# A change to a kernel

A Trainium2 kernel in raw Bass. Each change is traced through the code before it is run; then its result is given, and at the end why.

## The inputs

From the reference program:

~~~python
D_MODEL = 1024
BATCH = 1
SEQ = 512
DEPTH = 1
DEC_BATCH = 8
DEC_SEQ = 1
PAST_LEN = 4096
PAGE_SIZE = 128
MIX_WIDTH = D_MODEL
LRU_WIDTH = MIX_WIDTH // 2
LRU_HEADS = 8
LRU_HEAD_DIM = LRU_WIDTH // LRU_HEADS
CONV_WIDTH = 4
LRU_C = 8.0
MLA_WIDTH = MIX_WIDTH - LRU_WIDTH
MLA_HEADS = 8
QK_NOPE_DIM = 64
QK_ROPE_DIM = 32
QK_HEAD_DIM = QK_NOPE_DIM + QK_ROPE_DIM
V_HEAD_DIM = MLA_WIDTH // MLA_HEADS
Q_LORA_RANK = 256
KV_LORA_RANK = 128
ROPE_THETA = 10000.0
ATTN_SCALE = QK_HEAD_DIM ** -0.5
D_FF = 2816
FFN_CONV_WIDTH = 3
Q_BLOCK = 128
EPS = 1e-6
IN_COLS = 2 * LRU_WIDTH + Q_LORA_RANK + KV_LORA_RANK + QK_ROPE_DIM
IN_SPLITS = (LRU_WIDTH, 2 * LRU_WIDTH, 2 * LRU_WIDTH + Q_LORA_RANK,
             2 * LRU_WIDTH + Q_LORA_RANK + KV_LORA_RANK)
kernel_name = 'hymba_rglru_mla_convffn_adaln_step'
~~~

## The kernel

This version passes the check below. Parts that the changes do not touch are left out, as marked.

~~~python
import math
from contextlib import ExitStack
import concourse.bass as bass
from concourse import mybir
F32 = mybir.dt.float32
FR = mybir.dt.float32r
I32 = mybir.dt.int32
ALU = mybir.AluOpType
ACT = mybir.ActivationFunctionType
AX = mybir.AxisListType
RMAX = bass.bass_isa.ReduceOp.max
P = 128
D = 1024
KT = D // P
NP, NS = 512, 8
T = NP + NS
H = T // 2
# ... lines 18 to 21 left out
QK = NOPE + ROPE
# ... lines 23 to 26 left out
FT = FF // P
# ... lines 28 to 98 left out
class Steps:
    def __init__(self, eng, sem):
        self.eng, self.sem, self.n, self.base = eng, sem, 0, 0
# ... lines 102 to 109 left out
    def enter(self, i, per):
        self.start, self.base, self.n, self.per = self.n, self.n + i * per, 0, per
    def leave(self, laps):
        assert self.n == self.per, (self.n, self.per)
        self.n, self.base = self.start + laps * self.per, 0
# ... lines 115 to 144 left out
J_NQ, J_NKV, J_QS, J_GR, J_WT, J_QST, J_QA, J_SPREAD, J_NLRU = [J_IN[name] for name in ("nq", "nkv", "qs", "gr", "wt", "qst", "qa", "spread", "nlru")]
# ... lines 146 to 190 left out
def up_job(n):
    slot = (n + 1) % 4
    return slot + 4 * (BY_MLP[slot] + n // 4)
DOWN0 = 2 * FT
J_FT = up_job(DOWN0 + 2)
J_DOWN = [up_job(DOWN0 + m + (m >= 2)) for m in range(KT)]
J_Y = [up_job(DOWN0 + KT + n) for n in (1, 2, 3, 5)]
J_YL, J_YS = up_job(DOWN0 + KT + 4), up_job(DOWN0 + KT + 6)
XW = T + 12
XH = XW // 2
def build(nc, t):
    with ExitStack() as ctx:
        def sb(name, shape, dt=F32):
            return ctx.enter_context(nc.sbuf_tensor(name, shape, dt))
        def parts_at(name, shape, at):
            size = 4 * math.prod(shape[1:])
            return [nc.alloc_sbuf_tensor_at(f"{name}_{part}", shape, FR, offset=at + n * size) for n, part in enumerate(("high", "low"))]
# ... lines 208 to 213 stand in the diff
        xT = sb("xT", [P, KT, T])
        h_at = -(-nc.sbuf_base // 32) * 32
        hT = sb("hT", [P, KT, T])
        sq_at = -(-nc.sbuf_base // 32) * 32
        sq = sb("sq", [P, KT, T])
        rs = sb("rs", [P, T])
        modT = sb("modT", [P, 48, 9])
# ... lines 221 to 223 left out
        d8 = sb("d8", [P, KT, NS])
# ... lines 225 to 229 left out
        rw_at = -(-nc.sbuf_base // 32) * 32
        RW = sb("RW", [P, 12288])
        rb_at = -(-nc.sbuf_base // 32) * 32
        RB = sb("RB", [P, RB_SIZE])
# ... lines 234 to 240 left out
        x_tok = RB[:, 0:4 * D].rearrange("p (a d) -> p a d", a=4)
        xs_tok = RB[0:NS, 4 * D:5 * D]
        c_tok = RB[0:9, 5 * D:6 * D]
# ... lines 244 to 328 left out
        woH, woL = parts_at("output_weights", [P, 2, KT, P], rw_at + 4 * 8192)
        first_at = [rw_at + 4 * n for n in (4224, 5248, 6272)]
        woH0, woH1, woL0 = [nc.alloc_sbuf_tensor_at(f"first_output_weights{n}", [P, KT, P], FR, offset=at) for n, at in enumerate(first_at)]
        woL1 = nc.alloc_sbuf_tensor_at("first_output_weights3", [P, KT, P], FR, offset=sq_at + 4 * 3120)
# ... lines 333 to 339 left out
        sb("hidden_tail", [P, max(8, (rb_at + 4 * 2 * FT * T - nc.sbuf_base) // 4)])
        hH, hL = parts_at("normed", [P, KT, T], h_at)
        actH, actL = parts_at("hidden", [P, FT, T], rb_at)
        xH0 = nc.alloc_sbuf_tensor_at("gained_high", [P, KT - 1, XW], FR, offset=h_at)
        xH1 = nc.alloc_sbuf_tensor_at("gained_high_last", [P, 1, XW], FR, offset=rb_at + 4 * 7280)
        xL0 = nc.alloc_sbuf_tensor_at("gained_low", [P, KT, XW], FR, offset=rb_at + 4 * (RB_SIZE - KT * XW))
# ... lines 346 to 351 left out
        h1L = nc.alloc_sbuf_tensor_at("input_low", [P, KT, T], FR, offset=rw_at + 4 * 4096)
        wiH, wiL = parts_at("input_weights", [P, 2, KT, P], behind_at)
        assert nc.sbuf_base >= behind_at + 4 * 4 * KT * P
        wup = RW[:, 0:4096].rearrange("p (c k n) -> p c k n", c=2, k=2 * KT)
        wuH, wuL = parts_at("up_weights", [P, 2 * KT, P], rw_at + 4 * 4096)
# ... lines 357 to 362 stand in the diff
        GE = RW[:, 8192 + 4 * UW + 2 * T:8192 + 4 * UW + 3 * T]
        fs_tok = RB[0:4 * FT, 7816:7816 + NS * P].rearrange("p (b c) -> p b c", b=NS)
        y_tok = [RB[:, D * n:D * n + D] for n in range(5)]
        y_last = RB[:, 0:4 * D].rearrange("p (n d) -> p n d", n=4)[:, :, D - P:D]
        ft_tok = sq[0:4 * FT, :, :].rearrange("p k n -> p (k n)")[:, 1536:1536 + 5 * P]
        assert 2 * FT * P <= KT * T + 1536
        ps = [ctx.enter_context(nc.psum_tensor(f"ps{i}", [P, 2, 512], F32)) for i in range(4)]
        psum_full = [sem(f"psum_full{i}") for i in range(4)]
        psum_free = [sem(f"psum_free{i}") for i in range(4)]
        def halves(j, rows=(0, P)):
            return ps[j % 4][rows[0]:rows[1], :, 0:H]
        def flat(j):
            return ps[j % 4][:, :, :].rearrange("p a b -> p (a b)")
# ... lines 376 to 392 left out
        s_out = sem("outputs_stored")
# ... lines 394 to 435 left out
        s_krk = sem("rope_key_rows_set")
        s_msk = sem("scores_masked")
        s_sm = sem("decode_score_steps")
        s_d8 = sem("decode_residual_scaled")
        s_pads = sem("conv_pads_cleared")
# ... lines 441 to 446 stand in the diff
        s_srs = sem("samples_mixed_rstd_done")
        s_smix = sem("samples_mixed_done")
        s_smhi = sem("samples_mixed_high")
        s_smlo = sem("samples_mixed_low")
        s_xhi = sem("gained_high")
# ... lines 452 to 456 left out
        s_whi = sem("mlp_weights_high")
        s_wlo = sem("mlp_weights_low")
# ... lines 459 to 478 left out
        s_x2 = sem("x2_done")
# ... lines 480 to 494 left out
        def full(eng, j, lap=0):
            eng.wait_ge(psum_full[j % 4], j // 4 + 1 + lap)
        def claim(eng, j, lap=0):
            if j // 4 >= 1 or not isinstance(lap, int):
                eng.wait_ge(psum_free[j % 4], j // 4 + lap)
        def free_value(j, lap=0):
            return j // 4 + 1 + lap
# ... lines 502 to 528 left out
        def _(sp):
# ... lines 530 to 535 left out
            def modulation(c, slot, done):
                n, q = c // 4, c % 4
                sp.dma_start(ring[:, slot, :, :], wa[:, 2 * q:2 * q + 2, D * MOD_BLOCK[n]:D * MOD_BLOCK[n] + D]).then_inc(done, 16)
# ... lines 539 to 548 left out
            def x_half(h):
                sp.dma_start(x_tok[:, :, D // 2 * h:D // 2 * h + D // 2], x3[:, :, D // 2 * h:D // 2 * h + D // 2]).then_inc(s_x[h], 16)
# ... lines 551 to 585 left out
            sp.dma_start(t["o_lru_conv_s"][0, :, 0:2, :], t["state_lru_conv"][0, :, 1:3, :]).then_inc(s_out, 16)
            sp.dma_start(t["o_ffn_conv_s"][0, :, 0:1, :], t["state_ffn_conv"][0, :, 1:2, :]).then_inc(s_out, 16)
            for a in range(5):
                sp.wait_ge(psum_free[(J_LOUT[a]) % 4], free_value(J_LOUT[a]))
            sp.dma_start(t["o_kv_p"].rearrange("l b (a p) d -> p (l b a) d", p=P), otok[:, 0:4, 0:KV]).then_inc(s_out, 16)
            sp.dma_start(t["o_kr_p"].rearrange("l b (a p) d -> p (l b a) d", p=P), otok[:, 0:4, KV:KV + ROPE]).then_inc(s_out, 16)
            sp.dma_start(t["o_kv_s"].rearrange("l b s d -> (l b s) d"), otok[0:NS, 4, 0:KV]).then_inc(s_out, 16)
            sp.dma_start(t["o_kr_s"].rearrange("l b s d -> (l b s) d"), otok[0:NS, 4, KV:KV + ROPE]).then_inc(s_out, 16)
            for a in range(5, 7):
                sp.wait_ge(psum_free[(J_LOUT[a]) % 4], free_value(J_LOUT[a]))
            sp.dma_start(t["o_lru_h_p"].rearrange("l b w -> (l b) w"), lout[0:1, 0, :]).then_inc(s_out, 16)
            sp.dma_start(t["o_lru_h_s"].rearrange("l b w -> (l b) w"), lout[1:9, 0, :]).then_inc(s_out, 16)
            sp.dma_start(t["o_lru_conv_p"].rearrange("l b r w -> (l b r) w"), lout[0:3, 1, :]).then_inc(s_out, 16)
            sp.dma_start(t["o_lru_conv_s"][0, :, 2, :], lout[3:11, 1, :]).then_inc(s_out, 16)
# ... lines 600 to 619 left out
            with sp.Fori(1, FT // 2) as i:
                for e in range(2):
                    sp.wait_ge(s_wlo, 4 * i + 2 * e - 2)
                    up_weights(e, bass.ds(2 * P * i + P * e, P))
            def last_rows():
                sp.wait_ge(psum_free[J_FT % 4], free_value(J_FT))
# ... lines 626 to 629 left out
            for m in range(KT):
                if m == 1:
                    full(sp, up_job(2 * FT - 1))
                else:
                    sp.wait_ge(s_wlo, 2 * FT + 3 * max(m - 1, 0))
                sp.dma_start(wdn[:, m % 2, :, :], wd[:, :, P * m:P * m + P]).then_inc(s_wdn[m % 2], 16)
                if m == 5:
                    last_rows()
# ... lines 638 to 649 stand in the diff
            def add_squares(first, n, squares, added):
                for k in range(1, n):
                    pool.wait_ge(s_sq, squares + k + 1)
                    if k > 1:
                        pool.wait_ge(s_nsum, added + k - 1)
                    nc.gpsimd.tensor_tensor(sq[:, first, :], sq[:, first, :], sq[:, first + k, :], ALU.add).then_inc(s_nsum, 1)
# ... lines 656 to 665 left out
            def fetch(dst, src, rows, done):
                nc.gpsimd.indirect_dma_start(dst.rearrange("p c d -> p (c d)"), None, src, bass.IndirectOffsetOnAxis(ap=rows, axis=0)).then_inc(done, 16)
# ... lines 668 to 689 left out
            def recurrent_low(k):
                if k == 0:
                    pool.wait_ge(s_out, 16 * 10)
# ... lines 693 to 734 left out
            with pool.Fori(0, FT // 2) as i:
                for e in range(2):
                    for g in range(2):
                        pool.wait_ge(psum_free[(up_job(2 * e + g)) % 4], free_value(up_job(2 * e + g), i))
                        nc.gpsimd.tensor_copy(UT[:, :, bass.ds(FT * g + 2 * i + e, 1)], UU[e][:, g, NP:UW].unsqueeze(2)).then_inc(s_ut, 1)
        @block.tensor
        def _(pe):
            mm = nc.tensor.matmul
            def tr(out, in_, n):
                return nc.tensor.transpose(out, in_, ident[0:n, 0:n])
            def both(j, lhsT, src, start, stop, rows=(0, P), lap=0):
                for h in range(2):
                    last = mm(ps[j % 4][rows[0]:rows[1], h, 0:H], lhsT, src[:, h * H:(h + 1) * H], start=start, stop=stop)
                return last
# ... lines 749 to 756 left out
            last.then_inc(psum_full[J_C % 4], 1)
            def turn_x(k):
# ... lines 759 to 764 left out
                tr(flat(j)[:, NP:T], xs_tok[:, P * k:P * k + P], NS).then_inc(psum_full[j % 4], 1)
            def mod_chunk(n, q, arrived):
# ... lines 767 to 775 left out
                last.then_inc(s_ada_used if q < 3 else psum_full[j % 4], 1)
            def later_chunk(c):
                mod_chunk(2 + c // 4, c % 4, (s_ada2[c % 2], 16 * (c // 2 + 1)))
            def mod_columns(n):
                j = J_COL[n]
                claim(pe, j)
                pe.wait_ge(psum_free[J_ROW[n] % 4], free_value(J_ROW[n]))
                for m in range(2):
                    last = tr(flat(j)[:, P * m:P * m + P], rows_of(n)[:, P * m:P * m + P], P)
                last.then_inc(psum_full[j % 4], 1)
            def norm_sum(j, n, base, first=0):
# ... lines 787 to 790 left out
                last.then_inc(psum_full[j % 4], 1)
            def added_sum(j, tile, nth):
                claim(pe, j)
                pe.wait_ge(s_nsum, nth)
                both(j, ones, sq[:, tile, :], True, True).then_inc(psum_full[j % 4], 1)
            def first_chunk(n, q):
                mod_chunk(n, q, (s_ada[q], 16 * (n + 1)))
            pe.wait_ge(psum_free[J_C % 4], free_value(J_C))
# ... lines 799 to 807 left out
            tr(flat(J_PAR)[:, 0:NROWS], par_rows[0:NROWS, 0, :], NROWS).then_inc(psum_full[J_PAR % 4], 1)
            claim(pe, J_FPAR)
            tr(flat(J_FPAR)[:, 0:88], par_rows[0:88, 1, :], 88)
            tr(flat(J_FPAR)[:, 88:176], par_rows[0:88, 2, :], 88).then_inc(psum_full[J_FPAR % 4], 1)
# ... lines 812 to 816 left out
            last.then_inc(psum_full[J_STATE % 4], 1)
# ... lines 818 to 820 left out
            both(J_N1, ones, sq[:, 0, :], True, True).then_inc(psum_full[J_N1 % 4], 1)
# ... lines 822 to 829 left out
            def three(j, wH, wL, m, srcH, srcL, k, first, final):
                for n, (w, src) in enumerate(((wH, srcH), (wH, srcL), (wL, srcH))):
                    last = both(j, w[:, m, :], src[:, k, :], first and n == 0, final and n == 2)
                return last
            def w_in(n):
# ... lines 835 to 844 left out
                last.then_inc(psum_full[j % 4], 1)
# ... lines 846 to 853 left out
            for g in range(2):
                for k in range(LT):
# ... lines 856 to 858 left out
                    both(j, BD[:, g, k, :], XC[:, k, :], True, True).then_inc(psum_full[j % 4], 1)
# ... lines 860 to 862 left out
            mm(flat(J_GR)[:, 0:ROPE], ones[NOPE:QK, :], gdiag, start=True, stop=True).then_inc(psum_full[J_GR % 4], 1)
# ... lines 864 to 867 left out
            last.then_inc(psum_full[J_WT % 4], 1)
# ... lines 869 to 883 left out
            both(j, C("blk", QK, R)[:, NOPE:QK], sq[NOPE:QK, 3, :], True, True, R).then_inc(psum_full[j % 4], 1)
# ... lines 885 to 887 left out
            def queries(a):
# ... lines 889 to 894 left out
                last.then_inc(psum_full[j % 4], 1)
            def keys_and_values(a):
# ... lines 897 to 899 left out
                mm(flat(j)[:, 512:1024], kvT[:, P * a:P * a + P], wv, start=True, stop=True).then_inc(psum_full[j % 4], 1)
# ... lines 901 to 907 left out
            last.then_inc(psum_full[J_QS % 4], 1)
# ... lines 909 to 911 left out
            both(j, C("perm", QK, R)[:, NOPE:QK], krT[NOPE:QK, :], True, True, R).then_inc(psum_full[j % 4], 1)
# ... lines 913 to 930 left out
            last.then_inc(psum_full[J_QST % 4], 1)
            def stored_rows(a):
# ... lines 933 to 936 left out
                mm(flat(j)[0:n, KV:KV + ROPE], krT[NOPE:QK, P * a:P * a + n], C("ident", QK, R)[:, NOPE:QK],
                   start=True, stop=True).then_inc(psum_full[j % 4], 1)
            def stored_columns(n, src, c0, w):
# ... lines 940 to 943 left out
                last.then_inc(psum_full[j % 4], 1)
# ... lines 945 to 947 left out
            pe.wait_ge(psum_free[J_WT % 4], free_value(J_WT))
            for h in range(HEADS):
                last = mm(flat(J_QA)[:, NS * h:NS * h + NS], keyT[0:NOPE, P * h:P * h + P], gq8[:, h, :], start=True, stop=True)
            last.then_inc(psum_full[J_QA % 4], 1)
            keys_and_values(3)
            claim(pe, J_SPREAD)
            mm(flat(J_SPREAD)[:, 0:NS * HEADS], C("spread", P, R), QRS[NOPE:QK, :, :], start=True, stop=True).then_inc(psum_full[J_SPREAD % 4], 1)
# ... lines 955 to 961 left out
            both(J_NLRU, ones, lru_sq[:, 0, :], True, True).then_inc(psum_full[J_NLRU % 4], 1)
# ... lines 963 to 1027 left out
            def new_token_keys():
                bclaim("nk", 0)
                mm(bank("nk")[0:NS, :], kvT[:, NP:T], wkn[:, :], start=True, stop=True).then_inc(is_full("nk"), 1)
            def turn_max(u):
                bclaim("mt", u)
                pe.wait_ge(s_mx, u)
                tr(bank("mt")[0:HEADS, 0:P], mx[(u - 1) % 2], P).then_inc(is_full("mt"), 1)
            def spread_max(u):
                bclaim("mb", u)
                pe.wait_ge(s_am, u)
                mm(bank("mb")[:, 0:HEADS], ones[0:HEADS, :], dmax, start=True, stop=True).then_inc(is_full("mb"), 1)
# ... lines 1039 to 1049 left out
            def transposes(u, g):
# ... lines 1051 to 1059 left out
                tr(kflat(j)[:, 512:512 + P], kr_[e][:, 4 * g:4 * g + 4, :].rearrange("p c d -> p (c d)"), P).then_inc(key_full[j % 3], 1)
# ... lines 1061 to 1113 left out
            def out_products(m, k):
# ... lines 1115 to 1117 left out
                if k == KT - 1:
                    last.then_inc(psum_full[j % 4], 1)
# ... lines 1120 to 1145 left out
            mm(ps[J_NMP % 4][:, 0, :], ones, mix_sum, start=True, stop=True).then_inc(psum_full[J_NMP % 4], 1)
# ... lines 1147 to 1164 left out
            last.then_inc(psum_full[j % 4], 1)
# ... lines 1166 to 1170 left out
            last.then_inc(psum_full[J_NMLA % 4], 1)
# ... lines 1172 to 1186 left out
            for m in range(4, KT):
                if m == 6:
# ... lines 1189 to 1193 left out
                    last.then_inc(psum_full[J_FST % 4], 1)
# ... lines 1195 to 1198 left out
            def up_products(e, g, k):
                last = three(up_job(2 * e + g), wuH, wuL, KT * g + k, hH, hL, k, k == 0, k == KT - 1)
                if k == KT - 1:
                    last.then_inc(psum_full[up_job(2 * e + g) % 4], 1)
            def up_start(e, g, i):
                claim(pe, up_job(2 * e + g), i)
                pe.wait_ge(s_wlo, 4 * i + 2 * e + g + 1)
            def first_products(e, g, k):
# ... lines 1207 to 1211 left out
                if k == KT - 1:
                    last.then_inc(psum_full[j % 4], 1)
                return last
            for e in range(2):
                for g in range(2):
                    up_start(e, g, 0)
                    for k in range(KT):
# ... lines 1219 to 1225 left out
                        if (e, g, k) == (0, 0, 2):
                            claim(pe, J_N2)
                            pe.wait_ge(s_nsum, KT - 2)
                            both(J_N2, ones, sq[:, 0, :], True, False)
                        if (e, g, k) == (0, 0, 4):
                            pe.wait_ge(s_sq, 2 * KT + 8)
                            both(J_N2, ones, sq[:, KT - 1, :], False, True).then_inc(psum_full[J_N2 % 4], 1)
# ... lines 1233 to 1237 left out
                            pe.wait_ge(s_hlo, KT + k + 1)
                        up_products(e, g, k)
            with pe.Fori(2, FT // 2) as i:
                for e in range(2):
                    for g in range(2):
# ... lines 1243 to 1248 stand in the diff
                    j = J_Y[n]
                    claim(pe, j)
# ... lines 1251 to 1257 stand in the diff
                    for n, (a, b) in enumerate(PIECES):
                        if k == a:
# ... lines 1260 to 1268 stand in the diff
                    claim(pe, J_FT)
# ... lines 1270 to 1282 stand in the diff
        def _(act):
            A = nc.scalar.activation
            st = Steps(act, s_act)
            epsc = small[:, 0:1]
            def rstd(j, width, rows=(0, P), lap=0, dst=None):
                full(act, j, lap)
                dst = rs[rows[0]:rows[1], :] if dst is None else dst
                A(two(dst), halves(j, rows), ACT.Ln, bias=epsc[rows[0]:rows[1], :], scale=1.0 / width).then_inc(psum_free[j % 4], 1)
                act.wait_ge(psum_free[j % 4], free_value(j, lap))
# ... lines 1292 to 1299 left out
            for k in range(KT):
                j = J_XT[k]
                act.wait_ge(psum_free[j % 4], free_value(j))
                A(sq[:, k, :], xT[:, k, :], ACT.Square).then_inc(s_sq, 1)
            def in_high(n):
# ... lines 1305 to 1307 left out
                A(wiH[:, n % 2, :, :], RA[:, n % 3, :, :], ACT.Copy).then_inc(s_wihi, 1)
            rstd(J_N1, D).then_inc(s_rs, 1)
            in_high(0)
            act.wait_ge(s_shift, 1)
            for k in range(KT):
                act.wait_ge(s_hp, k + 1)
                A(hH[:, k, 0:NP], h1[:, k, 0:NP], ACT.Identity, bias=modT[:, k, 0:1]).then_inc(s_h, 1)
# ... lines 1315 to 1320 left out
            def latent(m, dst):
# ... lines 1322 to 1324 left out
                A(two(dst), halves(j, rows), ACT.Copy).then_inc(psum_free[j % 4], 1)
                act.wait_ge(psum_free[j % 4], free_value(j))
# ... lines 1327 to 1337 left out
            for k in range(LT):
                act.wait_ge(psum_free[(J_GATE[k]) % 4], free_value(J_GATE[k]))
            full(act, J_WT)
            A(keyT[0:NOPE, :], flat(J_WT)[0:NOPE, :], ACT.Copy).then_inc(psum_free[J_WT % 4], 1)
# ... lines 1342 to 1358 left out
            def gate_branch(k):
                j = J_WIN[LT + k]
                full(act, j)
                A(two(GG[:, k, :]), halves(j), ACT.Copy).then_inc(psum_free[j % 4], 1)
# ... lines 1363 to 1388 left out
            def key_squares(a):
                prep_squares(J_KV[a], key_sq[a % 2], 512)
                A(vtok[:, a, :], flat(J_KV[a])[:, 512:1024], ACT.Copy).then_inc(s_vtok, 1)
# ... lines 1392 to 1395 left out
            for k in range(LT):
                act.wait_ge(psum_free[J_WIN[LT + k] % 4], free_value(J_WIN[LT + k]))
            A(GG[:, :, :], GG[:, :, :], ACT.Gelu_apprx_tanh).then_inc(s_g, 1)
            nc.scalar.preload_act_table_set("natural_log_exp_and_others")
            def stored_rows(a):
# ... lines 1401 to 1405 left out
                A(otok[0:n, a, :], flat(j)[0:n, 0:KV + ROPE], ACT.Copy).then_inc(psum_free[j % 4], 1)
            def stored_columns(n, w):
                j = J_LOUT[5 + n]
                full(act, j)
                A(lout[0:w, n, :], flat(j)[0:w, 0:LW], ACT.Copy).then_inc(psum_free[j % 4], 1)
# ... lines 1411 to 1438 left out
            def latents(u, g):
# ... lines 1440 to 1442 left out
                A(turned[:, r, :], kflat(j)[:, 0:5 * P], ACT.Copy).then_inc(s_tT, 1)
                A(latH[:, r, :], kflat(j)[:, 0:4 * P], ACT.Copy).then_inc(key_free[j % 3], 1)
# ... lines 1445 to 1459 left out
            def mixed(u):
# ... lines 1461 to 1465 left out
                A(out[:, 1:3, :], halves_of[VD:2 * VD], ACT.Copy).then_inc(is_free("mix"), 1)
            def unit(u):
                for g in range(NG):
# ... lines 1469 to 1472 left out
                    for n in range(GT[g]):
# ... lines 1474 to 1482 left out
                        A(snd[u % 2][:, HEADS * c:HEADS * c + HEADS].rearrange("p (g h) -> p g h", g=2),
                          kslot(j)[:, :, 4 * NOPE:KWW], ACT.Copy).then_inc(key_free[j % 3], 1)
# ... lines 1485 to 1512 left out
            def recurrent_high(k):
                act.wait_ge(s_mix, LT)
                A(mixed_high[k], hT[:, k, :], ACT.Copy).then_inc(s_rhi, 1)
            def first_high(m):
                bfull(act, "pv", NS - 1)
                act.wait_ge(s_wo[m], 16)
                A(wo_high[m], woR[m], ACT.Copy).then_inc(s_wfhi, 1)
# ... lines 1520 to 1528 left out
            def out_high(m):
# ... lines 1530 to 1532 left out
                A(wo_high[m], woR[m % 3], ACT.Copy).then_inc(s_wohi, 1)
            full(act, J_NMP)
            rsp = rs[:, 0:NP]
            A(rsp, ps[J_NMP % 4][:, 0, :], ACT.Ln, bias=epsc, scale=1.0 / LW).then_inc(psum_free[J_NMP % 4], 1)
            act.wait_ge(psum_free[J_NMP % 4], free_value(J_NMP))
            A(rsp, rsp, ACT.Exp, scale=-0.5).then_inc(s_rs, 1)
            out_high(2)
            def mixed_part(k):
                act.wait_ge(s_mix, k + 1)
                A(mixed_high[k][:, 0:NP], hT[:, k, 0:NP], ACT.Copy).then_inc(s_mhi, 1)
# ... lines 1543 to 1547 left out
            act.wait_ge(psum_free[J_VP % 4], free_value(J_VP))
# ... lines 1549 to 1551 left out
            act.wait_ge(psum_free[J_NMLA % 4], free_value(J_NMLA))
            A(rs[:, NP:T], rs[:, NP:T], ACT.Exp, scale=-0.5).then_inc(s_srs, 1)
            act.wait_ge(s_smix, 1)
            A(mxH[:, :, NP:T], hT[:, LT:KT, NP:T], ACT.Copy).then_inc(s_smhi, 1)
            def up_high(c, g, loads, before=None, lap=0):
                act.wait_ge(s_wup[c], 32 * loads)
                if before is not None:
                    full(act, before, lap)
                A(wuH[:, KT * g:KT * g + KT, :], wup[:, c, KT * g:KT * g + KT, :], ACT.Copy).then_inc(s_whi, 1)
            def gained(k):
                act.wait_ge(s_x1, k + 1)
                A(sq[:, k, :], xT[:, k, :], ACT.Square).then_inc(s_sq, 1)
                A(x_high[k][:, 0:NP], xT[:, k, 0:NP], ACT.Identity, bias=small[:, 1:2], scale=gmod[:, k, 0:1]).then_inc(s_xhi, 1)
# ... lines 1565 to 1572 left out
            up_high(0, 0, 1)
            out_high(6)
            gained(4)
            up_high(0, 1, 1)
# ... lines 1577 to 1579 left out
            for h in range(2):
                ins = A(FS[:, :, NS * h:NS * h + NS].rearrange("p m n -> p n m"),
                        ps[J_FST % 4][:, h, 0:2 * FT * NS].rearrange("p (n m) -> p n m", n=NS), ACT.Copy)
# ... lines 1583 to 1586 left out
            rstd(J_N2, D).then_inc(s_rs, 1)
            def first_evacuate(n):
                j = up_job(n)
                act.wait_ge(s_first, n + 1)
                A(UU[n // 2][:, n % 2, 2:2 + NP], scaled_up[:, 0:NP], ACT.Identity, bias=shifts_up[n % 2][:, 0:1]).then_inc(psum_free[j % 4], 1)
            def normed_high(k):
# ... lines 1593 to 1595 left out
                else:
                    full(act, up_job(3))
                A(hH[:, k, :], h2[:, k, :], ACT.Identity, bias=modT[:, 3 * KT + k, 0:1]).then_inc(s_h, 1)
            def evacuate(m, i, e, g):
                act.wait_ge(s_cvfree, m + 1)
                j = up_job(2 * e + g)
                full(act, j, i)
# ... lines 1603 to 1618 stand in the diff
                if left >= 2:
                    up_high(e, 0, i + 2, up_job(2 * e + 2), i)
                if left >= 1:
                    evacuate(m + 1, i, e + 1, 0)
                act.wait_ge(s_cv, m + 1)
                A(GE, CV[1], ACT.Gelu_apprx_tanh).then_inc(s_ge, 1)
            up_high(1, 0, 1, up_job(0))
            act.wait_ge(s_pads, 2)
            first_evacuate(0)
            up_high(1, 1, 1, up_job(1))
            first_evacuate(1)
            up_high(0, 0, 2, up_job(2))
            for k in range(KT - 1):
                normed_high(k)
            up_high(0, 1, 2, up_job(3))
            normed_high(KT - 1)
            act.wait_ge(s_cv, 1)
            A(GE, CV[1], ACT.Gelu_apprx_tanh).then_inc(s_ge, 1)
            first_evacuate(2)
# ... lines 1638 to 1646 stand in the diff
            mlp(FT // 2 - 1, 1, 0)
            for m in range(1, KT):
                down_high(m)
                if m == 3:
                    full(act, J_FT)
                    A(ft_tok, flat(J_FT)[0:4 * FT, 0:5 * P], ACT.Copy).then_inc(psum_free[J_FT % 4], 1)
            for n in (1, 3):
                j = J_Y[n]
                full(act, j)
                A(y_tok[n][:, 0:D - P], flat(j)[:, 0:D - P], ACT.Copy).then_inc(psum_free[j % 4], 1)
            full(act, J_YS)
            A(y_tok[4][0:NS, :], flat(J_YS)[0:NS, :], ACT.Copy).then_inc(psum_free[J_YS % 4], 1)
        @block.vector
        def _(dve):
            V = nc.vector
            st = Steps(dve, s_dve)
            MUL, ADD, SUB = ALU.mult, ALU.add, ALU.subtract
            def copy_out(j, dst, src, ready=None):
                full(dve, j)
                V.tensor_copy(dst, src).then_inc(psum_free[j % 4], 1)
                dve.wait_ge(psum_free[j % 4], free_value(j))
# ... lines 1668 to 1670 left out
            def mod_columns(n):
# ... lines 1672 to 1674 left out
                for b in range(2):
                    ins = V.tensor_tensor(modT[:, m + b:m + 8:2, :], turned[:, b, :, 0:9],
# ... lines 1677 to 1692 left out
            for k in range(KT):
                j = J_XT[k]
                full(dve, j)
                V.tensor_copy(xT[:, k, :], flat(j)[:, 0:T]).then_inc(psum_free[j % 4], 1)
# ... lines 1697 to 1706 left out
            dve.wait_ge(psum_free[J_COL[0] % 4], free_value(J_COL[0]))
# ... lines 1708 to 1710 left out
            def scaled_input(k):
                V.scalar_tensor_tensor(h1[:, k, 0:NP], xT[:, k, 0:NP], gmod[:, k, 0:1], rs[:, 0:NP], MUL, MUL).then_inc(s_hp, 1)
            def input_low(k):
                dve.wait_ge(s_h, k + 1)
                V.scalar_tensor_tensor(h1L[:, k, 0:NP], h1[:, k, 0:NP], modT[:, k, 0:1], hH[:, k, 0:NP].bitcast(F32), ADD, SUB).then_inc(s_hlo, 1)
            def in_low(n):
                dve.wait_ge(s_wihi, n + 1)
                V.tensor_tensor(wiL[:, n, :, :], RA[:, n, :, :], wiH[:, n, :, :].bitcast(F32), SUB).then_inc(s_wilo, 1)
# ... lines 1719 to 1730 left out
            dve.wait_ge(psum_free[J_COL[1] % 4], free_value(J_COL[1]))
# ... lines 1732 to 1734 left out
            V.tensor_tensor(h1L[:, :, NP:T], dec, hH[:, :, NP:T].bitcast(F32), SUB).then_inc(s_dec, 1)
# ... lines 1736 to 1763 left out
            for k in range(LT):
# ... lines 1765 to 1767 left out
                dve.wait_ge(psum_free[j % 4], free_value(j))
# ... lines 1769 to 1807 left out
            for k in range(LT):
                j = J_GATE[LT + k]
                dve.wait_ge(psum_free[j % 4], free_value(j))
# ... lines 1811 to 1821 left out
            V.scalar_tensor_tensor(TA[:, :, :], TA[:, :, :], LN2, sq[:, 4:8, :], ADD, SUB).then_inc(s_tiny, 1)
# ... lines 1823 to 1841 left out
            def prep_queries(i, j, dst, heads, a, done):
                r = rr[(i + 1) % 2]
                dve.wait_ge(s_prs, i + 1)
                src = flat(j)[:, 0:heads * QK].rearrange("p (h d) -> p h d", d=QK)
# ... lines 1846 to 1867 left out
            dve.wait_ge(psum_free[j % 4], free_value(j))
# ... lines 1869 to 1884 left out
            for e in range(2):
                V.tensor_tensor(kwL[:, e, :, 0:4 * NOPE], wk2, kwH[:, e, :, 0:4 * NOPE].bitcast(F32), SUB).then_inc(s_kw, 1)
# ... lines 1887 to 1909 left out
            for i in range(2):
                src = flat(J_QST)[0:QK, P * i:P * i + P].rearrange("p (g n) -> p g n", g=4)[:, :, 0:NS]
                V.tensor_scalar(gq8[:, i:HEADS:2, :], src[0:NOPE], qscale[0:NOPE, :], None, MUL).then_inc(s_qg, 1)
                V.tensor_copy(QRS[NOPE:QK, :, i:HEADS:2], src[NOPE:QK].rearrange("p g n -> p n g")).then_inc(s_qg, 1)
# ... lines 1914 to 1924 left out
            src = flat(J_SPREAD)[:, 0:NS * HEADS].rearrange("p (b h) -> p b h", b=NS)
# ... lines 1926 to 1930 left out
            dve.wait_ge(psum_free[J_SPREAD % 4], free_value(J_SPREAD))
# ... lines 1932 to 1956 left out
            def shift(u):
                e = (u - 1) % 2
                bfull(dve, "mb", u)
                V.tensor_tensor(by_key(snd[e]), by_key(snd[e]), bank("mb")[:, 0:HEADS].unsqueeze(1).to_broadcast([P, ALLT, HEADS]), SUB).then_inc(is_free("mb"), 1)
# ... lines 1961 to 1968 left out
            def split_queries(u):
# ... lines 1970 to 1973 left out
                V.tensor_tensor(kwL[:, e, :, 4 * NOPE:KWW], q, kwH[:, e, :, 4 * NOPE:KWW].bitcast(F32), SUB).then_inc(s_kwq, 1)
# ... lines 1975 to 2067 left out
            def low_part(k):
                dve.wait_ge(s_mhi, k - LT + 1)
                V.tensor_tensor(mixed_low[k][:, 0:NP], hT[:, k, 0:NP], mixed_high[k][:, 0:NP].bitcast(F32), SUB).then_inc(s_mlo, 1)
            def out_low(m):
                dve.wait_ge(s_wohi, m - 1)
                V.tensor_tensor(wo_low[m], woR[m % 3], wo_high[m].bitcast(F32), SUB).then_inc(s_wolo, 1)
# ... lines 2074 to 2097 left out
            V.tensor_tensor(mxL[:, :, NP:T], hs, mxH[:, :, NP:T].bitcast(F32), SUB).then_inc(s_smlo, 1)
            low_part(KT - 1)
            def residual(j, m, gate, done, nth):
                g = modT[:, gate + m, 0:1]
                full(dve, j)
                b0, b1 = ps[j % 4][:, 0, 0:H], ps[j % 4][:, 1, 0:NP - H]
                V.tensor_tensor(d8[:, m, :], ps[j % 4][:, 1, NP - H:H], modT[:, gate + m, 1:9], MUL).then_inc(s_d8, 1)
                v = st.did(V.scalar_tensor_tensor(xT[:, m, 0:H], b0, g, xT[:, m, 0:H], MUL, ADD))
                V.scalar_tensor_tensor(xT[:, m, H:NP], b1, g, xT[:, m, H:NP], MUL, ADD).then_inc(psum_free[j % 4], 1)
                dve.wait_ge(s_d8, nth)
                st.need(v)
                dve.wait_ge(psum_free[j % 4], free_value(j))
                V.tensor_tensor(xT[:, m, NP:T], xT[:, m, NP:T], d8[:, m, :], ADD).then_inc(done, 1)
            def up_low(c, g, nth):
                dve.wait_ge(s_whi, nth)
                V.tensor_tensor(wuL[:, KT * g:KT * g + KT, :], wup[:, c, KT * g:KT * g + KT, :],
                                wuH[:, KT * g:KT * g + KT, :].bitcast(F32), SUB).then_inc(s_wlo, 1)
            st.seq(V.tensor_scalar(gmod[:, :, :], modT[:, 4 * KT:5 * KT, :], 1.0, None, ADD))
            V.tensor_tensor(gmod[:, :, :], gmod[:, :, :], pr("norm2_g", 0, KT).unsqueeze(2).to_broadcast([P, KT, 9]), MUL).then_inc(s_gain, 1)
            dve.wait_ge(s_rlo, LT)
            shift = modT[:, 3 * KT:4 * KT, :]
            st.did(V.tensor_tensor(dshift, shift[:, :, 1:9], shift[:, :, 0:1].to_broadcast([P, KT, NS]), SUB))
# ... lines 2120 to 2124 left out
            for hi, lo, x in parts:
                st.did(V.tensor_tensor(lo[:, :, T:T + 9], x, hi[:, :, T:T + 9].bitcast(F32), SUB))
                st.did(V.tensor_tensor(lo[:, :, T + 9:XW], x[:, :, 0:3], hi[:, :, T + 9:XW].bitcast(F32), SUB))
            dve.wait_ge(s_gain, 2)
            def gained_low(k):
                dve.wait_ge(s_xhi, k + 1)
                V.scalar_tensor_tensor(x_low[k][:, 0:NP], xT[:, k, 0:NP], gmod[:, k, 0:1], x_high[k][:, 0:NP].bitcast(F32), MUL, SUB).then_inc(s_xlo, 1)
            def gained_samples(a, b):
                dve.wait_ge(s_x1, b)
                hi = xH0[:, a:b, NP:T] if b < KT else xH1[:, :, NP:T]
                st.seq(V.tensor_tensor(gs[:, a:b, :], xT[:, a:b, NP:T], gmod[:, a:b, 1:9], MUL))
                st.seq(V.tensor_copy(hi, gs[:, a:b, :]))
                V.tensor_tensor(xL0[:, a:b, NP:T], gs[:, a:b, :], hi.bitcast(F32), SUB).then_inc(s_xs, 1)
            def attended(m):
                residual(J_WO[m], m, 2 * KT, s_x1, m + 1)
            attended(0)
# ... lines 2141 to 2149 stand in the diff
            attended(4)
            out_low(6)
            gained_low(3)
            gained_samples(0, 4)
            up_low(0, 1, 2)
            attended(5)
            out_low(7)
            gained_low(4)
            gained_low(5)
            attended(6)
            gained_samples(4, KT - 1)
            gained_low(6)
            attended(7)
            gained_samples(KT - 1, KT)
            gained_low(7)
            dve.wait_ge(psum_free[J_FST % 4], free_value(J_FST))
# ... lines 2166 to 2168 left out
            def scaled(k):
                V.tensor_tensor(h2[:, k, NP:T], gsr[:, k, :], dshift[:, k, :], ADD)
                V.scalar_tensor_tensor(h2[:, k, 0:NP], xT[:, k, 0:NP], gmod[:, k, 0:1], rs[:, 0:NP], MUL, MUL).then_inc(s_hp, 1)
            def normed_low(k):
                dve.wait_ge(s_h, KT + k + 1)
                V.scalar_tensor_tensor(hL[:, k, :], h2[:, k, :], modT[:, 3 * KT + k, 0:1], hH[:, k, :].bitcast(F32), ADD, SUB).then_inc(s_hlo, 1)
            def first_scaled(n):
                j = up_job(n)
                full(dve, j)
                if n > 0:
                    dve.wait_ge(psum_free[up_job(n - 1) % 4], free_value(up_job(n - 1)))
                shift = shifts_up[n % 2]
                st.did(V.tensor_copy(shift, ps[j % 4][:, 1, T - XH:T + 9 - XH]))
                st.did(V.tensor_tensor(scaled_up[:, 0:XH], ps[j % 4][:, 0, 0:XH], rs[:, 0:XH], MUL))
                st.seq(V.tensor_tensor(scaled_up[:, XH:T], ps[j % 4][:, 1, 0:T - XH], rs[:, XH:T], MUL))
# ... lines 2184 to 2187 left out
            scaled(1)
            first_scaled(0)
            up_low(1, 0, 3)
            for k in range(2, KT):
                scaled(k)
# ... lines 2193 to 2200 stand in the diff
                    j = up_job(2 * e + g)
                    dve.wait_ge(psum_free[j % 4], free_value(j, i))
                    u, cv = UU[e][:, g, :], CV[g]
                    w = [fpar[:, bass.ds(2 * FT * n + FT * g + m, 1)] for n in range(4)]
                    fs = FS[:, bass.ds(FT * g + m, 1), :].rearrange("p o (b r) -> p (o b) r", r=2)
# ... lines 2206 to 2211 left out
            def hidden(m):
                dve.wait_ge(s_ge, m + 1)
                st.seq(V.tensor_tensor(CV[0], CV[0], GE, MUL))
                hi, lo = [x[:, bass.ds(m, 1), :].rearrange("p o n -> p (o n)") for x in (actH, actL)]
                st.seq(V.tensor_copy(hi, CV[0]))
                V.tensor_tensor(lo, CV[0], hi.bitcast(F32), SUB).then_inc(s_hid, 1)
# ... lines 2218 to 2227 stand in the diff
                if left >= 2:
                    up_low(e, 0, 2 * m + 5)
                hidden(m)
            first_scaled(1)
            up_low(1, 1, 4)
            convolved(0, 0)
            up_low(0, 0, 5)
            for k in range(KT - 1):
                normed_low(k)
            up_low(0, 1, 6)
            normed_low(KT - 1)
            first_scaled(2)
            first_scaled(3)
# ... lines 2241 to 2252 stand in the diff
            for m in range(KT):
                if m == KT - 1:
                    for n in (0, 2):
# ... lines 2256 to 2266 stand in the diff
        "kv_lora_norm_g", "k_rope_norm_g", "w_ukv", "k_nope_norm_g", "lru_out_norm_g", "mla_out_norm_g", "w_o", "norm2_g",
        "w_up", "ffn_conv_w", "ffn_conv_b", "w_down"]
_OUTS = [("o_y_p", (1, NP, D)), ("o_y_s", (NS, 1, D)), ("o_kv_p", (1, 1, NP, KV)), ("o_kr_p", (1, 1, NP, ROPE)),
         ("o_lru_h_p", (1, 1, LW)), ("o_lru_conv_p", (1, 1, 3, LW)), ("o_ffn_conv_p", (1, 1, 2, 2 * FF)),
         ("o_kv_s", (1, NS, 1, KV)), ("o_kr_s", (1, NS, 1, ROPE)), ("o_lru_h_s", (1, NS, LW)),
# ... lines 2272 to 2290 left out
~~~

## The check

Each version is built for the chip and then run in the instruction-level simulator with its race detector on. The run must end, and the outputs must be finite and agree with the reference within bounds. A version can fail by a data race, a semaphore race, a deadlock, NaN or inf, wrong values, a read of memory that it has not written, or a refusal by the build. The simulator fills memory that was never written with NaN and refuses most reads of bytes that still belong to an earlier tile.

## Change 1, to the kernel above

~~~diff
--- before.py
+++ after.py
@@ -208,6 +208,7 @@
         def sem(name):
             return ctx.enter_context(nc.semaphore(name))
         cst = sb("cst", [P, NCONST])
+        par_rows_at = -(-nc.sbuf_base // 32) * 32
         par_rows = sb("par_rows", [P, 3, P])
         par = sb("par", [P, NROWS])
         fpar = sb("fpar", [P, 4 * 2 * FT])
@@ -357,6 +358,12 @@
         wdn = RW[:, 0:2 * FT * P].rearrange("p (c k n) -> p c k n", c=2, k=FT)
         wdH, wdL = zip(parts_at("down_weights0", [P, FT, P], h_at), parts_at("down_weights1", [P, FT, P], rw_at + 4 * 2 * FT * P))
         PIECES = ((0, 3), (3, FT // 2), (FT // 2, FT))
+        first_down_high = nc.alloc_sbuf_tensor_at("first_down_weights_high", [P, 3, P], FR, offset=par_rows_at)
+        first_down_low = nc.alloc_sbuf_tensor_at("first_down_weights_low", [P, 3, P], FR, offset=rw_at + 4 * 11840)
+        def down_part(part, m, a, b):
+            if m == 0 and b <= 3:
+                return (first_down_high if part is wdH else first_down_low)[:, a:b, :]
+            return part[m % 2][:, a:b, :]
         UW = 2 + T
         UU = [RW[:, 8192 + 2 * UW * e:8192 + 2 * UW * (e + 1)].rearrange("p (g n) -> p g n", g=2) for e in range(2)]
         CV = [RW[:, 8192 + 4 * UW + T * g:8192 + 4 * UW + T * (g + 1)] for g in range(2)]
@@ -441,6 +448,10 @@
         s_ut = sem("last_rows_kept")
         s_qbd = sem("decode_rope_queries_done")
         s_x1 = sem("x1_done")
+        s_down_half = sem("last_down_first_half_done")
+        s_xh = sem("last_tile_first_half_added")
+        s_yh = sem("last_columns_first_half_turned")
+        s_yd = sem("last_columns_first_half_copied")
         s_msum = sem("mixed_squares_added")
         s_msq = sem("last_mixed_squares_done")
         s_ssq = sem("samples_mixed_squares_done")
@@ -638,12 +649,15 @@
             for n in range(4):
                 sp.wait_ge(psum_free[J_Y[n] % 4], free_value(J_Y[n]))
                 sp.dma_start(t["o_y_p"][0, P * n:P * n + P, 0:D - P], y_tok[n][:, 0:D - P]).then_inc(s_out, 16)
+            ylo = t["o_y_p"].rearrange("b (n p) d -> p (b n) d", p=P)[:, :, D - P:D]
+            sp.wait_ge(s_yd, 1)
+            sp.dma_start(ylo[:, 0:2, :], y_last[:, 0:2, :]).then_inc(s_out, 16)
             sp.wait_ge(psum_free[J_YL % 4], free_value(J_YL))
-            sp.dma_start(t["o_y_p"].rearrange("b (n p) d -> p (b n) d", p=P)[:, :, D - P:D], y_last).then_inc(s_out, 16)
+            sp.dma_start(ylo[:, 2:4, :], y_last[:, 2:4, :]).then_inc(s_out, 16)
             sp.wait_ge(psum_free[J_YS % 4], free_value(J_YS))
             sp.dma_start(t["o_y_s"].rearrange("b s d -> (b s) d"), y_tok[4][0:NS, :]).then_inc(s_out, 16)
             sp.wait_ge(s_kept, 16 * 3)
-            sp.wait_ge(s_out, 16 * 16)
+            sp.wait_ge(s_out, 16 * 17)
         @block.gpsimd
         def _(pool):
             nc.gpsimd.memset(BD[:, :, :, :], 0.0).then_inc(s_bdz, 1)
@@ -1243,6 +1257,12 @@
                         up_start(e, g, i)
                         for k in range(KT):
                             up_products(e, g, k)
+            def down_products(m, k, h):
+                j = J_DOWN[m]
+                wH, wL = [down_part(part, m, k, k + 1)[:, 0, :] for part in (wdH, wdL)]
+                for n, (w, src) in enumerate(((wH, actH), (wH, actL), (wL, actH))):
+                    last = mm(ps[j % 4][:, h, 0:H], w, src[:, k, H * h:H * h + H], start=(k == 0 and n == 0), stop=(k == FT - 1 and n == 2))
+                return last
             def first_columns(first):
                 pe.wait_ge(s_x2, KT - 1)
                 for n in range(first, first + 2):
@@ -1251,7 +1271,7 @@
                     for k in range(KT - 1):
                         last = tr(flat(j)[:, P * k:P * k + P], xT[:, k, P * n:P * n + P], P)
                     last.then_inc(psum_full[j % 4], 1)
-            for m in range(KT):
+            for m in range(KT - 1):
                 j = J_DOWN[m]
                 claim(pe, j)
                 for k in range(FT):
@@ -1260,9 +1280,9 @@
                             pe.wait_ge(s_wlo, 2 * FT + 3 * m + n + 1)
                     if m == 0 and k in (0, FT - 2, FT - 1):
                         pe.wait_ge(s_hid, max(k + 1, FT - 2))
-                    if m == KT - 1 and k in (4, 14):
-                        first_columns(k // 14 * 2)
-                    last = three(j, wdH[m % 2], wdL[m % 2], k, actH, actL, k, k == 0, k == FT - 1)
+                    wH, wL = [down_part(part, m, k, k + 1)[:, 0, :] for part in (wdH, wdL)]
+                    for n, (w, src) in enumerate(((wH, actH), (wH, actL), (wL, actH))):
+                        last = both(j, w, src[:, k, :], k == 0 and n == 0, k == FT - 1 and n == 2)
                 last.then_inc(psum_full[j % 4], 1)
                 if m == 1:
                     pe.wait_ge(s_ut, 2 * FT)
@@ -1270,13 +1290,30 @@
                     for q in range(5):
                         last = tr(flat(J_FT)[0:4 * FT, P * q:P * q + P], UT[:, 2 * q:2 * q + 2, :].rearrange("p i m -> p (i m)"), P)
                     last.then_inc(psum_full[J_FT % 4], 1)
-            claim(pe, J_YS)
-            for k in range(KT - 1):
-                tr(flat(J_YS)[0:NS, P * k:P * k + P], xT[:, k, NP:T], P)
-            claim(pe, J_YL)
+            m, j = KT - 1, J_DOWN[KT - 1]
+            claim(pe, j)
+            for h in range(2):
+                for k in range(FT):
+                    for n, (a, b) in enumerate(PIECES):
+                        if h == 0 and k == a:
+                            pe.wait_ge(s_wlo, 2 * FT + 3 * m + n + 1)
+                    if (h, k) in ((0, 8), (1, 2)):
+                        first_columns(2 * h)
+                    last = down_products(m, k, h)
+                    if (h, k) == (1, 12):
+                        claim(pe, J_YS)
+                        for q in range(KT - 1):
+                            tr(flat(J_YS)[0:NS, P * q:P * q + P], xT[:, q, NP:T], P)
+                    if (h, k) == (1, 14):
+                        claim(pe, J_YL)
+                        pe.wait_ge(s_xh, 1)
+                        for n in range(2):
+                            y = tr(flat(J_YL)[:, P * n:P * n + P], xT[:, KT - 1, P * n:P * n + P], P)
+                        y.then_inc(s_yh, 1)
+                last.then_inc(s_down_half if h == 0 else psum_full[j % 4], 1)
             pe.wait_ge(s_x2, KT)
-            for n in range(4):
-                last = tr(flat(J_YL)[:, P * n:P * n + P], xT[:, KT - 1, P * n:P * n + P], P)
+            for n in range(2, 4):
+                last = tr(flat(J_YL)[:, 512 + P * n - 256:512 + P * n - 128], xT[:, KT - 1, P * n:P * n + P], P)
             last.then_inc(psum_full[J_YL % 4], 1)
             tr(flat(J_YS)[0:NS, D - P:D], xT[:, KT - 1, NP:T], P).then_inc(psum_full[J_YS % 4], 1)
         @block.scalar
@@ -1603,16 +1640,20 @@
                 A(two(UU[e % 2][:, g, 2:UW]), halves(j), ACT.Copy).then_inc(psum_free[j % 4], 1)
             def down_high(m):
                 act.wait_ge(s_wdn[m % 2], 16 * (m // 2 + 1))
-                full(act, up_job(2 * FT - 1) if m < 2 else J_DOWN[m - 2])
+                if m > 0:
+                    full(act, up_job(2 * FT - 1) if m < 2 else J_DOWN[m - 2])
                 if m == 1:
                     act.wait_ge(s_hid, FT)
                     act.wait_ge(s_ut, 2 * FT)
                 for a, b in PIECES:
-                    A(wdH[m % 2][:, a:b, :], wdn[:, m % 2, a:b, :], ACT.Copy).then_inc(s_whi, 1)
-            def mlp(i, e, left):
+                    if m == 0 and a > 0:
+                        full(act, up_job(2 * FT - 1))
+                    A(down_part(wdH, m, a, b), wdn[:, m % 2, a:b, :], ACT.Copy).then_inc(s_whi, 1)
+            def mlp(i, e, left, high=True):
                 m = 2 * i + e
                 if left >= 1:
-                    up_high(1 - e, 1, i + 1 + e, up_job(2 * e + 1), i)
+                    if high:
+                        up_high(1 - e, 1, i + 1 + e, up_job(2 * e + 1), i)
                 else:
                     down_high(0)
                 evacuate(m, i, e, 1)
@@ -1638,9 +1679,12 @@
             first_evacuate(3)
             up_high(1, 0, 2, up_job(4))
             evacuate(2, 0, 2, 0)
+            up_high(1, 1, 2, up_job(5))
             act.wait_ge(s_cv, 2)
             A(GE, CV[1], ACT.Gelu_apprx_tanh).then_inc(s_ge, 1)
-            with act.Fori(1, FT // 2 - 1) as i:
+            mlp(1, 0, 2, False)
+            mlp(1, 1, 2)
+            with act.Fori(2, FT // 2 - 1) as i:
                 mlp(i, 0, 2)
                 mlp(i, 1, 2)
             mlp(FT // 2 - 1, 0, 1)
@@ -2141,9 +2185,9 @@
             out_low(4)
             attended(1)
             attended(2)
+            out_low(5)
+            attended(3)
             gained_low(0)
-            attended(3)
-            out_low(5)
             gained_low(1)
             gained_low(2)
             up_low(0, 0, 1)
@@ -2193,8 +2237,8 @@
             def down_low(m):
                 for n, (a, b) in enumerate(PIECES):
                     dve.wait_ge(s_whi, 2 * FT + 3 * m + n + 1)
-                    V.tensor_tensor(wdL[m % 2][:, a:b, :], wdn[:, m % 2, a:b, :],
-                                    wdH[m % 2][:, a:b, :].bitcast(F32), SUB).then_inc(s_wlo, 1)
+                    V.tensor_tensor(down_part(wdL, m, a, b), wdn[:, m % 2, a:b, :],
+                                    down_part(wdH, m, a, b).bitcast(F32), SUB).then_inc(s_wlo, 1)
             def convolved(i, e):
                 m = 2 * i + e
                 for g in range(2):
@@ -2218,10 +2262,11 @@
                 dve.wait_ge(s_hid, m + 1)
                 dve.wait_ge(s_ut, 2 * m + 2)
                 dve.sem_inc(s_cvfree, 1)
-            def mlp(i, e, left):
+            def mlp(i, e, left, low=True):
                 m = 2 * i + e
                 if left >= 1:
-                    up_low(1 - e, 1, 2 * m + 4)
+                    if low:
+                        up_low(1 - e, 1, 2 * m + 4)
                 else:
                     down_low(0)
                 convolved(i, e)
@@ -2241,12 +2286,15 @@
             hidden(0)
             up_low(1, 0, 7)
             convolved(0, 1)
+            up_low(1, 1, 8)
             hidden(1)
-            with dve.Fori(1, FT // 2 - 1) as i:
-                st.enter(i - 1, 24)
+            mlp(1, 0, 2, False)
+            mlp(1, 1, 2)
+            with dve.Fori(2, FT // 2 - 1) as i:
+                st.enter(i - 2, 24)
                 mlp(i, 0, 2)
                 mlp(i, 1, 2)
-            st.leave(FT // 2 - 2)
+            st.leave(FT // 2 - 3)
             mlp(FT // 2 - 1, 0, 1)
             mlp(FT // 2 - 1, 1, 0)
             down_low(1)
@@ -2256,11 +2304,25 @@
                         j = J_Y[n]
                         full(dve, j)
                         V.tensor_copy(y_tok[n][:, 0:D - P], flat(j)[:, 0:D - P]).then_inc(psum_free[j % 4], 1)
-                residual(J_DOWN[m], m, 5 * KT, s_x2, KT + m + 1)
+                if m < KT - 1:
+                    residual(J_DOWN[m], m, 5 * KT, s_x2, KT + m + 1)
                 if m + 2 < KT:
                     down_low(m + 2)
+            j, m = J_DOWN[KT - 1], KT - 1
+            g = modT[:, 5 * KT + m, 0:1]
+            dve.wait_ge(s_down_half, 1)
+            V.scalar_tensor_tensor(xT[:, m, 0:H], ps[j % 4][:, 0, 0:H], g, xT[:, m, 0:H], MUL, ADD).then_inc(s_xh, 1)
+            dve.wait_ge(s_yh, 1)
+            V.tensor_copy(y_last[:, 0:2, :], flat(J_YL)[:, 0:2 * P].rearrange("p (n d) -> p n d", n=2)).then_inc(s_yd, 1)
+            full(dve, j)
+            V.tensor_tensor(d8[:, m, :], ps[j % 4][:, 1, NP - H:H], modT[:, 5 * KT + m, 1:9], MUL).then_inc(s_d8, 1)
+            V.scalar_tensor_tensor(xT[:, m, H:NP], ps[j % 4][:, 1, 0:NP - H], g, xT[:, m, H:NP], MUL, ADD).then_inc(psum_free[j % 4], 1)
+            dve.wait_ge(s_d8, 2 * KT)
+            dve.wait_ge(s_xh, 1)
+            dve.wait_ge(psum_free[j % 4], free_value(j))
+            V.tensor_tensor(xT[:, m, NP:T], xT[:, m, NP:T], d8[:, m, :], ADD).then_inc(s_x2, 1)
             full(dve, J_YL)
-            V.tensor_copy(y_last, flat(J_YL)[:, 0:4 * P].rearrange("p (n d) -> p n d", n=4)).then_inc(psum_free[J_YL % 4], 1)
+            V.tensor_copy(y_last[:, 2:4, :], flat(J_YL)[:, 512:512 + 2 * P].rearrange("p (n d) -> p n d", n=2)).then_inc(psum_free[J_YL % 4], 1)
 _INS = ["x_prompt", "x_sample", "cache_kv_latent", "cache_k_rope", "state_lru_h", "state_lru_conv", "state_ffn_conv",
         "page_table", "c_prompt", "c_sample", "w_ada", "b_ada", "norm1_g", "w_in", "lru_conv_w", "lru_conv_b", "lru_w_a",
         "lru_b_a", "lru_w_x", "lru_b_x", "lru_lambda", "q_lora_norm_g", "w_uq", "q_nope_norm_g", "q_rope_norm_g",
~~~

### Trace

1. Hunks in order.
- `par_rows_at` records the byte offset of `par_rows` [P,3,P], rounded up to 32.
- `first_down_high` [P,3,P] FR sits at `par_rows_at`; `first_down_low` at RW word 11840; `down_part` selects them for m=0, b<=3.
- Four new semaphores: `s_down_half`, `s_xh`, `s_yh`, `s_yd`.
- SP: the `y_last` store becomes two; the final wait rises from 16*16 to 16*17.
- PE: `down_products`; loop m to KT-2; last m split by half h; `first_columns` at (0,8),(1,2); J_YS at (1,12); J_YL at (1,14), later half in its second bank.
- ACT: `down_high(0)` converts its first piece before the `full`; `mlp(1,..)` peeled; one `up_high` hoisted.
- DVE: `gained_low(0)` reordered; `down_low` through `down_part`; mirror of the peel; new tail.

2. Is the new memory disjoint? RW has 12288 words. `first_down_low` takes 3*128=384 words, 11840 to 12224. UW=522, T=520. UU: 8192 to 8192+4*522=10280. CV: 10280 to 11320. GE: 8192+2088+1040=11320 to 11840. So the low part begins exactly where GE ends. `wuL` covers 4096+2048=6144 to 8192. `wdH1` is rw+4*2*22*128=5632 words, 2816 each: 5632 to 8448 and 8448 to 11264. No overlap with 11840. The scaled_up and shifts_up names are in lines left out; other tenants of 11840 to 12224 cannot be seen.

3. `par_rows` reuse: its readers are the PE transposes J_PAR and J_FPAR, near the start. The ACT write occurs after `full` of late jobs that follow those transposes in PE order, so the read is done. The rounded-up offset: `cst` has 128*NCONST words or similar; if `sbuf_base` was not a multiple of 32, the allocator of `sb` could pad differently, but the same idiom serves `h_at` and `rw_at`. The tensor is 1536 bytes, equal to par_rows.

4. `down_part` shapes. For m=0, `down_part(wdH,0,0,3)` gives [:,0:3,:]; pieces (3,11),(11,22) give `part[0]`, since b>3. PE passes k,k+1: k=0,1,2 have b<=3, so first_down; k=3 has b=4, so `part[0][:,3:4,:]`. Consistent. `part is wdH`: wdH is a tuple from zip, identity holds. `[:, 0, :]` on an alloc slice is a [P,128] lhsT. Legal.

5. Early first piece in `down_high(0)`. It waits `s_wdn[0]` at 16, reads `wdn` slot 0 (RW words 0 to 2816), writes par_rows bytes, increments `s_whi`. Does the wdn load race with wup reading? SP m=0 waits `s_wlo` 2*FT, unchanged: all up_low reads of wup complete? wup is 4096 words; wdn slot 0 covers 0 to 2816, slot c=0 of wup is 0 to 2048, c=1 2048 to 4096. up_low total 2*FT=44; after all, wup is free. Count: up_low in mlp: the loads total 44 still if peel keeps them. ACT: up_high order: (0,0,1),(0,1,1),(1,0,1),(1,1,1),(0,0,2),(0,1,2),(1,0,2), now (1,1,2) hoisted; then mlp(1,0,2,False) skips its up_high(1,1,2,up_job(1)...).

6. Check the hoisted one. Originally mlp(1,0): `up_high(1,1,i+1+e=2, up_job(1), 1)`. up_job(2*0+1)=up_job(1) with lap 1: the job numbered 4 later, up_job(5). Does up_job(n+4)= up_job(n)+4? slot same, n//4 +1, so j+4, j//4+1: full value matches. `up_job(5)` with lap 0 matches. wuH group g=1 is overwritten after product up_job(5) has completed, i.e. PE has consumed weights of e=0,g=1,i=1. Weight buffer wuH has just two groups; up_job(5) is i=1,e=0,g=1, the last reader. The next, up_job(7), uses (1,1,2). Good.

7. Does hoisting before `GE` of `s_cv` 2 deadlock? ACT waits full(up_job(5)). PE up_job(5) claims psum_free of its slot (freed by evacuating up_job(1), done) and needs s_wlo 4*1+0+1+1=6, up_low(0,1,6) given before. Its predecessor up_job(4) claims slot of up_job(0), done; up_job(4) needs s_wlo 5. hH products of those need only PE order and, for up_job(4), `s_hlo` from DVE's `normed_low`, given before: up_job(2),(3) done by `first_evacuate`. `evacuate(2,0,2,0)` is job 4 already. So PE reaches 5 without later ACT work. DVE: `up_low(1,1,8)` after convolved(0,1), before hidden(1): needs s_whi 8, which ACT gives with no wait on DVE beyond s_cvfree for evacuate(2): m=2 needs s_cvfree>=3? `act.wait_ge(s_cvfree, m + 1)` in order unchanged. convolved(0,1) provides s_cv before? hidden(1) needs s_ge 2, ACT's GE after up_high. No cycle. wuL group 1 is overwritten: s_whi 8 implies up_job(5) full, so the low readers are done too.

8. s_whi interleaving. ACT order: 7th (1,0,2), 8th (1,1,2), then mlp(1,0): skipped, evacuate(2,1,0,1), left>=2: up_high(0,0,3,up_job(2),1) is 9th. DVE: up_low(1,0,7), (1,1,8), then mlp(1,0,low False): up_low(0,0,2*2+5=9). Matches. mlp(1,1): up_high(0,1,3,...) 10th; up_low(0,1,2*3+4=10). OK. Loop i from 2 then.

9. Loop and Steps. `st.enter(i-2,24)`, 24 per two mlp. Laps: range 2 to FT//2-1=10, giving 8 laps; leave(FT//2-3=8). Originally 1 to 10: 9 = FT//2-2. OK. Peeled mlp(1,..) in DVE run outside the loop with int i; `bass.ds(int,1)` slicing was already used at FT//2-1 and 0. ACT `st` does not use enter in its loop in the shown lines; unchanged.

10. s_wlo. Down piece counts: 44+3m+n+1. ACT m=0 first piece increments 45. ACT's early piece is before `evacuate(m,i,e,1)` in the last mlp(10,1,0). Previously `full(up_job(43))` preceded; up_job(2*FT-1) is still waited before piece 2, which writes h_at memory (hH read by last up job). `wdH0` 3*128 words on are there. Fine. Then `evacuate(21,...,1)` follows. down_low(0) DVE: first piece waits s_whi 45, writes 11840. Later pieces need full(43) by ACT. Same DVE-before-convolved order as before, no new cycle: up_job(42) freed by evacuate in mlp(10,0)'s tail (left 1), up_job(43) claims the slot of up_job(39), evacuated earlier. OK.

SP m=1 waits full(up_job(43)), m=2 waits s_wlo 44+3=47: slot 0 reads all done. m=2 wdH[0] overwritten under full(J_DOWN[0]). OK.

11. Job numbering versus PE order in the last tile. J_DOWN[m]=up_job(44+m+(m>=2)); m=7 is n=52, slot (53)%4=1. J_Y n=1,2,3,5 → up_job(44+8+n)=53,54,55,57: slots 2,3,0,2. J_YL: n=56, slot 1. J_YS: 58, slot 3. Claims: J_Y 53, 54 at (0,8); 55, 57 at (1,2); 57 follows 53 in slot 2. J_YS 58 follows 54 in slot 3. J_YL 56 follows 52 in slot 1 — the slot of J_DOWN[7] itself. At (1,14) `claim(pe, J_YL)` waits `psum_free[1]` at j//4, which requires J_DOWN[7] to be freed.

12. Verify slot 1. up_job(n): slot=(n+1)%4. n=52: 53%4=1. n=56: 57%4=1. J_YL=`up_job(DOWN0 + KT + 4)`=44+8+4=56. J_DOWN[7]: DOWN0+m+(m>=2)=44+7+1=52. So 52 and 56 do share slot 1, and J_YL=J_DOWN[7]+4. The claim waits for value J_YL//4 = J_DOWN[7]//4+1 = free_value(J_DOWN[7]).

13. Who gives that increment? DVE's `V.scalar_tensor_tensor(xT[:, m, H:NP], ...).then_inc(psum_free[j % 4], 1)`, after `full(dve, j)`, which waits psum_full of J_DOWN[7], incremented by PE after (1,21). PE stands at (1,14), in order. What could meet it otherwise: every slot-1 job increments `psum_free[1]` once, and the diff adds no other increment there. DVE's other new increments go to `s_xh`, `s_yd`, `s_d8`, `s_x2`. So the wait cannot be met: PE waits for DVE's free, DVE waits for `psum_full`, and that needs PE's products (1,14 onwards is only the transposes, but k=15 to 21 and the `then_inc` come after).

14. Could the constants differ? FT = 2816/128 = 22 and KT = 8 from the printed inputs; the lines for `J_YL` and `J_DOWN` lie outside every hunk. `BY_MLP[slot]` is the same for both, so it cancels. In the earlier version the claim of J_YL followed the last `then_inc(psum_full)`, so it could be met; the move to (1,14) puts it inside the group that holds the slot. Both banks of `ps[1]` are in question too: half 0 is bank 0, and J_YL columns 0:256 are also bank 0, which fits the author's wish to reuse a drained bank, yet the claim covers the whole slot.

15. Remaining places. `s_out` 17 matches one extra DMA. `s_xh` is raised after reading bank 0, so the transposes would be ordered behind that read. `ylo[:, 0:2, :]` shapes match `y_last`. DVE copying J_YL bank 0 while PE writes bank 1 of the same slot uses different banks. On DVE, `for n in (0,2)` at m=7 waits J_Y[0] and J_Y[2]; J_Y[2] is job 55, issued at (1,2), needing only slot 0's J_DOWN[6], so that completes; then DVE waits `s_down_half`, met, `s_xh` is given, then `s_yh`, which PE never raises. DVE therefore stops at `dve.wait_ge(s_yh, 1)`, even before `full(dve, j)`.

16. `gained_low(0)` moved behind `out_low(5)` and `attended(3)`: the matching ACT order at lines 1565 to 1572 is left out; nothing printed shows a cycle there.

17. Weighing: the memory reuse, the peel and the counts close in the printed lines. The claim of J_YL at (1,14) waits for the release of J_DOWN[7], whose release follows PE instructions behind the claim. It holds on every schedule. The forecast is a deadlock of PE and DVE, with ACT's and SP's last waits hanging behind them.

Verdict before the run: it deadlocks (chance of passing: 4 in 100).

### Result

The version failed with a data race.

~~~text
RaceCondition: Single-core race (core 0)
READ(hidden_high_66) without proper synchronization with prior op WRITE(RB) which is DVE instruction #1282, but this READ is only synchronized with DVE instructions through #1281.
Prior Instruction I-11555 : DVE TensorCopy wait:S[psum_full2]>=35 out=[dt.float32@RB_set:[[13200, 128], [1, 896]]] in=[dt.float32@ps2_set:[[1024, 128], [1, 896]]]  update:S[psum_free2]++1
Current Instruction I-7161 :  PE Matmult out=[dt.float32@ps1_set+512:[[1024, 128], [1, 260]]] in=[dt.float32r@hidden_high_66_set+260:[[11440, 128], [1, 260]], dt.float32r@down_weights1_high_78_set:[[2816, 128], [1, 128]]] start_tensor_calc=True stop_tensor_calc=False tile_size=(128, 128) tile_position=(0, 0) 
~~~

## Trying a fix

The `RB` write is DVE's copy of `J_Y[0]` (slot 2) into `y_tok[0]`, words 0 to 896. The PE read at `hidden_high` +260, 260 wide, is `actH` tile 0, half 1, of the last down product. The change's `(0, 8)` entry releases that copy before half 1 rereads `actH`; `(1, 2)` is likewise too early. At 520 words a tile, `y_tok[0]` and `y_tok[1]` end at word 1920, inside tile 3; `y_tok[2]` and `y_tok[3]` end at 3968, inside tile 7. The repair must hand out the pairs after half 1 has passed tiles 3 and 7: `(1, 4)` and `(1, 8)`. The deadlock of steps 11 to 14, `claim(pe, J_YL)` inside `J_DOWN[7]`, lies behind it. Only drained bank 0 is written there, so `s_xh` is the needed wait.

~~~diff
--- before.py
+++ after.py
@@ -1298,6 +1298,6 @@
                         if h == 0 and k == a:
                             pe.wait_ge(s_wlo, 2 * FT + 3 * m + n + 1)
-                    if (h, k) in ((0, 8), (1, 2)):
-                        first_columns(2 * h)
+                    if h == 1 and k in (4, 8):
+                        first_columns(k // 8 * 2)
                     last = down_products(m, k, h)
                     if (h, k) == (1, 12):
@@ -1306,5 +1306,4 @@
                             tr(flat(J_YS)[0:NS, P * q:P * q + P], xT[:, q, NP:T], P)
                     if (h, k) == (1, 14):
-                        claim(pe, J_YL)
                         pe.wait_ge(s_xh, 1)
                         for n in range(2):
~~~

Every row copy now follows the last read of the `actH` tiles it overwrites. Without the claim, `s_xh` orders bank 0 behind DVE's read, and `s_x2` at `KT` orders bank 1 behind both of its readers. DVE needs job 55 from `(1, 8)` before it gives `s_xh`, which PE awaits only at `(1, 14)`, so no cycle remains. The open risk is the tail: its store and semaphore counts. The printed counts close, so a pass is likely. Chance of passing: 88 in 100.

The patched version passed the check.

The run confirms both moves together: no race and no deadlock is left in the simulator (the patched version was not run on a chip). It cures the fault without an added wait. Neither hunk ran alone, so the deadlock rests on the code. Given up is the overlap of the first row transposes and copies with half 0; DVE's `s_xh` waits for job 55 as before, and that job is now issued at `(1, 8)`, not at `(1, 2)`. No other place needs mending in the printed lines.

## Why change 1 failed

A copy may overwrite operands only after the last product that reads them. Before the change, `three` did both halves of each k together, so calls at k = 4 and 14 came late enough. By the code a chip could compute with overwritten operands too.

The second rule: a claim of a slot cannot stand before the `psum_full` increment its previous job's release needs; formerly `claim(pe, J_YL)` came after it.

The trace in hindsight. Step 15 followed the `for n in (0,2)` copies only as semaphore waits and never asked what `y_tok` overwrites. Steps 2 and 3 checked overlap for the new tensors only, so step 17's "the memory reuse ... close" was unearned. The printed `y_tok = [RB[:, D * n:D * n + D] ...` and `parts_at("hidden", [P, FT, T], rb_at)` put both on the same words.

Step 2 was also wrong that other tenants of 11840 to 12224 cannot be seen: the printed `woH, woL = parts_at("output_weights", [P, 2, KT, P], rw_at + 4 * 8192)` puts `woL` at words 10240 to 12288. That overlap played no part in this failure.

The deadlock of steps 11 to 13 recounts correctly. It was not reached, because the raced read at (1, 0) comes earlier on PE's queue. The patched version drops the claim, and `s_xh` guards the early transposes. Step 17 thus forecast only the later of the two faults.

To carry over. When a loop is split so that some reads of a buffer move later, list every tensor placed over that buffer and check that each of its writes still comes after the last read of the bytes it overwrites.
